# A change to a kernel

A Trainium2 kernel in Tile. Each change is traced through the code before it is run; then its result is given, and at the end why.

## The inputs

From the reference program:

~~~python
D_MODEL = 1024
BATCH = 1
SEQ = 512
DEPTH = 2
DA_HEADS = 4
DA_QK_DIM = 64
DA_V_DIM = 2 * DA_QK_DIM
DA_ROT_DIM = DA_QK_DIM // 4
ROPE_THETA = 500000.0
Q_BLOCK = 128
RET_HEADS = 4
RET_QK_DIM = 32
RET_V_DIM = 2 * RET_QK_DIM
RET_THETA = 10000.0
RET_CHUNK = 128
POOL_GROUPS = 4
POOL_DIM = 64
POOL_WINDOWS = (2, 4, 8, 16)
DA_WIDTH = DA_HEADS * DA_V_DIM
RET_WIDTH = RET_HEADS * RET_V_DIM
POOL_WIDTH = POOL_GROUPS * POOL_DIM
MIX_WIDTH = DA_WIDTH + RET_WIDTH + POOL_WIDTH
SPLIT_SIZES = (DA_HEADS * 2 * DA_QK_DIM, DA_HEADS * 2 * DA_QK_DIM, DA_WIDTH,
               RET_HEADS * RET_QK_DIM, RET_HEADS * RET_QK_DIM, RET_WIDTH, RET_WIDTH,
               POOL_WIDTH)
IN_WIDTH = 2560
D_FF = 2816
CONV_WIDTH = 3
EPS = 1e-6
HEAD_DIM = 64
N_HEADS_TOTAL = D_MODEL // HEAD_DIM
N_SB_HEADS = N_HEADS_TOTAL // 4
DIL_GROUPS = ((128, 1), (512, 4), (2048, 16))
N_DIL_GROUPS = len(DIL_GROUPS)
HEADS_PER_GROUP = (N_HEADS_TOTAL - N_SB_HEADS) // N_DIL_GROUPS
def setup_inputs(seed=0):
    out = dict(first_inputs(seed))
    for name, value in second_inputs(seed + 1).items():
        if name != "x":
            out[name + "_2"] = value
    return out
def setup_inputs(seed=0):
    import zlib
    import numpy as np
    out = dict(_drawn_inputs(seed))
    spreads = {}
    factors = {'norm_ffn1_2': 4.159, 'norm_mix_2': 3.731, 'norm_ffn2_2': 4.237}
    for name, (base, spread) in spreads.items():
        noise = np.random.default_rng([zlib.crc32(name.encode()), seed]).standard_normal(out[name].shape)
        drawn = base * np.exp(spread * noise) if base else spread * noise
        out[name] = __import__('jax').numpy.asarray(drawn.astype(out[name].dtype))
    for name, factor in factors.items():
        out[name] = (out[name] * factor).astype(out[name].dtype)
    return out
~~~

## The kernel

This version passes the check below. Parts that the changes do not touch are left out, as marked.

~~~python
import math
from contextlib import ExitStack
import ml_dtypes
import numpy as np
import concourse.bass as bass
import concourse.tile as tile
from concourse import mybir
from concourse._compat import with_exitstack
F32 = mybir.dt.float32
F32R = mybir.dt.float32r
BF = mybir.dt.bfloat16
AF = mybir.ActivationFunctionType
OP = mybir.AluOpType
AX = mybir.AxisListType.X
L = 2
D = 1024
T = 512
NT = T // 128
KD = D // 128
FF = 2816
KF = FF // 128
EPS = 1e-6
NEG = -1e30
CHUNK = 1024
MM3 = 640
STAGES = [(kind, l) for l in range(L) for kind in ("mix1", "mlp1")]
STAGES += [(kind, l) for l in range(L) for kind in ("ffn1", "mix2", "ffn2")]
MIX_ORDER = (0, 1, 4, 5, 6, 7, 2, 3)
N_CHUNKS = {"mix1": 20 + 8, "mlp1": 2 * KF + KF, "ffn1": 3 * KF, "ffn2": 3 * KF, "mix2": 40 + 4 + 8}
class Stream:
    def __init__(self, nc, raw_pool, split_pool, n_raw, n_split):
        self.nc, self.raw_pool, self.split_pool = nc, raw_pool, split_pool
        self.n_raw, self.n_split = n_raw, n_split
        self.specs, self.raw, self.parts = [], {}, {}
        self.loaded = self.split = self.taken = 0
        self.done = set()
        self.oldest = 0
    def load_ahead(self):
        while self.loaded < len(self.specs) and self.loaded - self.split < self.n_raw:
            t = self.raw_pool.tile([128, CHUNK], F32, name="wraw")
            self.nc.sync.dma_start(t, self.specs[self.loaded])
            self.raw[self.loaded] = t
            self.loaded += 1
    def split_ahead(self):
        while self.split < len(self.specs) and self.split - self.oldest < self.n_split:
            self.load_ahead()
            t = self.raw.pop(self.split)
            hi = self.split_pool.tile([128, CHUNK], F32R, name="whi")
            lo = self.split_pool.tile([128, CHUNK], F32R, name="wlo")
            self.nc.scalar.activation(hi, t, AF.Copy)
            self.nc.vector.tensor_sub(lo, t, hi.bitcast(F32))
            self.parts[self.split] = (hi, lo)
            self.split += 1
            self.load_ahead()
    def take(self):
        i = self.taken
        self.taken += 1
        self.split_ahead()
        return i, self.parts[i]
    def release(self, i):
        self.done.add(i)
        del self.parts[i]
        while self.oldest in self.done:
            self.done.remove(self.oldest)
            self.oldest += 1
        self.split_ahead()
class Background:
    def __init__(self):
        self.work, self.credit = [], 0.0
class Block:
    def __init__(self, tc, ctx, a, out):
        self.tc, self.nc, self.a, self.out = tc, tc.nc, a, out
        pool = lambda name, bufs=1, **kw: ctx.enter_context(tc.tile_pool(name=name, bufs=bufs, **kw))
        self.const = pool("const")
        self.keep = pool("keep")
        self.small = pool("small", 4)
        self.gains = pool("gains", 2)
        self.sq = pool("sq", 1)
        raw, parts = pool("wraw", 3), pool("wparts", 4)
        self.psum = pool("psum", 4, space=bass.MemoryType.PSUM)
        ctx.enter_context(tc.manual_schedule())
        self.st = Stream(self.nc, raw, parts, 3, 4)
        self.bg, self.side = Background(), Background()
        self.pending, self.clock = [], 0.0
        self.dense_tag = "a"
        self.n_half = 4
    def tick(self, ns):
        self.clock += ns
        while self.pending and self.pending[0][0] <= self.clock:
            self.pending.pop(0)[2]()
        for b in (self.bg, self.side):
            b.credit += ns
            while b.work and b.credit > 0:
                b.credit -= self.step(b)
            if not b.work:
                b.credit = min(b.credit, 0.0)
    @staticmethod
    def step(b):
        try:
            return next(b.work[0])
        except StopIteration:
            b.work.pop(0)
            return 0.0
    def until(self, ready):
        while not ready():
            for b in (self.bg, self.side):
                if b.work:
                    self.step(b)
    def drain(self):
        self.until(lambda: not self.bg.work and not self.side.work)
    def bank(self, tag, name):
        return self.psum.tile([128, 512], F32, name=name, tag=tag)
    def flip(self):
        self.dense_tag = "b" if self.dense_tag == "a" else "a"
    def split_to(self, hi, lo, src, copy_from=None):
        self.nc.scalar.activation(hi, src, AF.Copy)
        self.nc.vector.tensor_sub(lo, src, hi.bitcast(F32))
    def rstd(self, out, ss, n):
        w = ss.shape[-1]
        self.nc.gpsimd.tensor_scalar(out, ss, 1.0 / n, EPS, op0=OP.mult, op1=OP.add)
        self.nc.gpsimd.tensor_tensor(out, out, self.mhalf[:, :w], op=OP.pow)
    def load_gain(self, src):
        g = self.gains.tile([128, D], F32, name="gain")
        self.nc.sync.dma_start(g, bass.AP(tensor=src.tensor, offset=src.offset, ap=[[0, 128], [1, D]]))
        return g
    def mm3a(self, ps, w, h, first, last):
        mm = self.nc.tensor.matmul
        mm(ps, w[0], h[0], start=first, stop=False)
        mm(ps, w[0], h[1], start=False, stop=False)
        mm(ps, w[1], h[0], start=False, stop=last)
    def mm3b(self, ps, h, w, first, last):
        mm = self.nc.tensor.matmul
        mm(ps, h[0], w[0], start=first, stop=False)
        mm(ps, h[0], w[1], start=False, stop=False)
        mm(ps, h[1], w[0], start=False, stop=last)
    def square_sum(self, acc, src, scale=1.0):
        s = self.sq.tile([128, 512], BF, name="sqs")
        self.nc.scalar.activation(s, src, AF.Square, scale=scale, accum_out=acc)
    def x_ready(self, t, n, ss):
        self.square_sum(ss[:, n:n + 1], self.X[:, t, n * 512:(n + 1) * 512])
    def new_h(self):
        self.H = (self.keep.tile([128, KD, T], F32R, name="h_hi"), self.keep.tile([128, KD, T], F32R, name="h_lo"))
    def x_rstd(self, ss):
        r = self.small.tile([128, 2], F32, name="rs")
        self.nc.gpsimd.tensor_add(r[:, 0:1], ss[:, 0:1], ss[:, 1:2])
        self.rstd(r[:, 1:2], r[:, 0:1], D)
        return r[:, 1:2]
    def scaled_rows(self, t, r, gain):
        parts = []
        for n in range(2):
            xn = self.small.tile([128, 512], F32, name="xn", bufs=4)
            self.nc.vector.scalar_tensor_tensor(xn, self.X[:, t, n * 512:(n + 1) * 512], r,
                                                gain[:, n * 512:(n + 1) * 512], op0=OP.mult, op1=OP.mult)
            parts.append(xn)
        return parts
    def to_h(self, t, parts, tag):
        nc = self.nc
        for n in range(2):
            p = self.psum.tile([128, 4, 128], F32, name="ph", tag=tag)
            for j in range(4):
                nc.tensor.transpose(p[:, j, :], parts[n][:, j * 128:(j + 1) * 128], self.ident)
            hi = self.H[0][:, 4 * n:4 * n + 4, t * 128:(t + 1) * 128]
            lo = self.H[1][:, 4 * n:4 * n + 4, t * 128:(t + 1) * 128]
            self.split_to(hi, lo, p)
    def later(self, ns, t, f):
        self.pending.append((self.clock + ns, t, f))
        self.pending.sort(key=lambda x: x[0])
    def flush(self, t):
        while True:
            i = next((i for i, x in enumerate(self.pending) if x[1] <= t), None)
            if i is None:
                return
            self.pending.pop(i)[2]()
    def fm(self, evacs, halves=False):
        tag = self.dense_tag
        blocks = []
        n = self.n_half if halves else 0
        if halves and n < len(evacs):
            self.fm(evacs[:n], True)
            return self.fm(evacs[n:])
        groups = [evacs] if halves else [[e] for e in evacs]
        for group in groups:
            got = []
            for e in group:
                if not halves:
                    got.append((self.st.take(), self.bank(tag, "pa"), e))
            if halves:
                for h in range(2):
                    self.flush(2 * h + 1)
                    for j, e in enumerate(group):
                        if h == 0:
                            got.append((self.st.take(), self.bank(tag, "pa"), e))
                        (i, w), ps, _ = got[j]
                        c = slice(h * 256, (h + 1) * 256)
                        self.fm_block(ps, w, c, 256)
                        if h == 1:
                            self.st.release(i)
                            got[j][2](ps)
            else:
                for (i, w), ps, e in got:
                    self.fm_block(ps, w, slice(0, 512), 512)
                    self.st.release(i)
                    e(ps)
    def fm_block(self, ps, w, c, n):
        for k in range(KD):
            wk = [x[:, k * 128:(k + 1) * 128] for x in w]
            self.mm3a(ps[:, c], wk, [x[:, k, c] for x in self.H], k == 0, k == KD - 1)
            self.tick(MM3 * n / 512)
    def tm(self, nk, width, rows, evac, tag, tail=0):
        per = CHUNK // width
        n_chunks = nk // per
        head = max(0, n_chunks - tail)
        ps = [self.psum.tile([128, width], F32, name="pb", tag=tag) for _ in range(NT)]
        def one(w, k, t):
            j = k % per
            wk = [x[:, j * width:(j + 1) * width] for x in w]
            self.mm3b(ps[t], rows(k, t), wk, k == 0, k == nk - 1)
            self.tick(MM3 * width / 512)
        for c in range(head):
            i, w = self.st.take()
            for k in range(c * per, (c + 1) * per):
                for t in range(NT):
                    one(w, k, t)
            self.st.release(i)
        if head == n_chunks:
            for t in range(NT):
                evac(t, ps[t])
            return
        got = [self.st.take() for _ in range(head, n_chunks)]
        for t in range(NT):
            for c, (i, w) in enumerate(got):
                for k in range((head + c) * per, (head + c + 1) * per):
                    one(w, k, t)
                if t == NT - 1 and c < 1:
                    self.st.release(i)
            evac(t, ps[t])
        for i, w in got[1:]:
            self.st.release(i)
    def finish(self, nk, rows, gain, scale=None, post=None, final=False):
        nc = self.nc
        gain = self.load_gain(gain)
        post = post if post is None else self.load_gain(post)
        first, last = self.dense_tag, ("b" if self.dense_tag == "a" else "a")
        ss = [self.small.tile([128, 2], F32, name=f"ss{t}", tag="ss", bufs=8) for t in range(NT)]
        if post is not None:
            y0 = [None] * NT
            ys = [self.small.tile([128, 4], F32, name=f"ys{t}", tag="ss", bufs=8) for t in range(NT)]
        def part0(t, ps):
            if post is None:
                x = self.X[:, t, :512]
                nc.vector.scalar_tensor_tensor(x, ps, scale, x, op0=OP.mult, op1=OP.add)
                self.x_ready(t, 0, ss[t])
            else:
                y0[t] = ps
                self.square_sum(ys[t][:, 0:1], ps)
        def part1(t, ps):
            if post is None:
                x = self.X[:, t, 512:]
                nc.vector.scalar_tensor_tensor(x, ps, scale, x, op0=OP.mult, op1=OP.add)
                normed(t)
                return
            self.square_sum(ys[t][:, 1:2], ps)
            nc.gpsimd.tensor_add(ys[t][:, 2:3], ys[t][:, 0:1], ys[t][:, 1:2])
            self.rstd(ys[t][:, 3:4], ys[t][:, 2:3], D)
            def add():
                for n, src in ((0, y0[t]), (1, ps)):
                    x = self.X[:, t, n * 512:(n + 1) * 512]
                    nc.vector.scalar_tensor_tensor(src, src, ys[t][:, 3:4], post[:, n * 512:(n + 1) * 512],
                                                   op0=OP.mult, op1=OP.mult)
                    nc.vector.tensor_add(x, x, src)
                    if n == 0:
                        self.x_ready(t, 0, ss[t])
                normed(t)
            self.later(1600, t, add)
        def normed(t):
            self.x_ready(t, 1, ss[t])
            r = self.x_rstd(ss[t])
            def rows_of_h():
                parts = self.scaled_rows(t, r, gain)
                if final:
                    for n in range(2):
                        nc.sync.dma_start(self.out[0, t * 128:(t + 1) * 128, n * 512:(n + 1) * 512], parts[n])
                else:
                    self.later(1800 if t < NT - 1 else math.inf, t, lambda: self.to_h(t, parts, first))
            self.later(2300 if post is None else 4300, t, rows_of_h)
        self.tm(nk, 512, rows, part0, first)
        if not final:
            self.new_h()
        self.tm(nk, 512, rows, part1, last, tail=3 if post is None else 4)
        self.dense_tag = last
        self.n_half = 4
        if final:
            self.flush(NT)
    def begin(self, gain):
# ... lines 295 to 298 left out
        rows = {}
        def chain(t):
            ss = self.small.tile([128, 2], F32, name="ss", tag="ss", bufs=8)
            for n in range(2):
                self.x_ready(t, n, ss)
            rows[t] = self.scaled_rows(t, self.x_rstd(ss), gain)
        def turn(t):
            self.to_h(t, rows.pop(t), "b")
            if t + 2 < NT:
                chain(t + 2)
# ... lines 309 to 312 left out
    def mlp(self, conv, next_gain, final, post=None):
        nc = self.nc
        hid = (self.phase.tile([128, KF, T], F32R, name="hid_hi"), self.phase.tile([128, KF, T], F32R, name="hid_lo"))
        acts = {}
        def put(f, h):
            nc.scalar.activation(hid[0][:, f], h, AF.Copy)
            nc.vector.tensor_sub(hid[1][:, f], h, hid[0][:, f].bitcast(F32))
        def swiglu(i, ps):
            f, up = divmod(i, 2)
            if not up:
                g = self.phase.tile([128, 512], F32, name="act", bufs=3)
                nc.scalar.activation(g, ps, AF.Silu)
                acts[f] = g
            else:
                g = acts.pop(f)
                nc.vector.tensor_mul(g, g, ps)
                put(f, g)
        def conv_gelu(i, ps):
            f, val = divmod(i, 2)
            cw, cb = conv
            c = self.phase.tile([128, 512], F32, name="cv", tag="act", bufs=3)
# ... lines 334 to 347 left out
        self.flip()
        rows = lambda k, t: [x[:, k, t * 128:(t + 1) * 128] for x in hid]
        self.finish(KF, rows, next_gain, scale=0.5, post=post, final=final)
    def mlp1(self, l, next_gain, final):
        nc, a = self.nc, self.a
        cw = self.phase.tile([128, 3, 2 * KF], F32, name="cw")
        cb = self.phase.tile([128, 2 * KF], F32, name="cb")
        nc.sync.dma_start(cw, a["conv_w"][l])
        nc.sync.dma_start(cb, a["conv_b"][l])
        post = a["norm_mlp_post"][l]
        self.mlp((cw, cb), next_gain, final, post)
    def ffn(self, l, next_gain, final):
        self.mlp(None, next_gain, final)
    def scratch(self, name):
        return self.phase.tile([128, 512], F32, name=name, tag="scr", bufs=self.n_scr)
    def spare(self, name):
        return self.small.tile([128, 512], F32, name=name, tag="xn", bufs=4)
    def rope(self, out, ps, mask, cos, sin):
        nc = self.nc
        sh = self.scratch("sh")
        nc.vector.stream_shuffle(sh, ps, mask)
        nc.vector.tensor_mul(out, ps, cos)
        nc.gpsimd.tensor_mul(sh, sh, sin)
        nc.gpsimd.tensor_add(out, out, sh)
    ROPE16 = [i ^ 8 if i < 16 else i for i in range(32)]
    ROPE32 = [i ^ 16 for i in range(32)]
    def fm_parts(self, tag, bufs):
        return [self.phase.tile([128, T], F32R, name=f"{tag}_{s}", tag=tag, bufs=bufs) for s in ("hi", "lo")]
    def load_masks(self):
        self.bg_tag = "b" if self.dense_tag == "a" else "a"
        w = sum(n for _, n in BF_CONSTS)
        t = self.phase.tile([128, w], BF, name="masks")
        self.nc.gpsimd.dma_start(t, self.a["c_bf"])
        at = 0
        for name, width in BF_CONSTS:
            setattr(self, name, t[:, at:at + width])
            at += width
    def mix1(self, l, next_gain, final):
        nc, a, ph = self.nc, self.a, self.phase
        self.n_scr = 8
        lam_init = 0.8 - 0.6 * math.exp(-0.3 * l)
        load = nc.sync.dma_start
        rope_da = ph.tile([128, 2, T], F32, name="rope_da")
        load(rope_da, a["c_rope16"])
        rope_da = rope_da[:, 0], rope_da[:, 1]
        lams = self.scratch("lams")[:, :256].rearrange("p (a d) -> p a d", a=4)
        s = a["lambdas"][l]
        load(lams, bass.AP(tensor=s.tensor, offset=s.offset, ap=[[0, 128], [64, 4], [1, 64]]))
        cols = ph.tile([128, 8], F32, name="cols")
        load(cols, a["mix_cols"][l])
        pw = ph.tile([128, 2, 128], F32, name="pw")
        band = ph.tile([128, 4, 128], F32, name="band")
        bedge = ph.tile([128, 2, 4, 16], F32, name="bedge")
        rope_q, rope_k = [[self.scratch(f"rope_{s}{j}") for j in range(2)] for s in "qk"]
        def late_loads():
            load = nc.gpsimd.dma_start
            self.load_masks()
            for src, tabs in (("c_rope_rq", rope_q), ("c_rope_rk", rope_k)):
                for j in range(2):
                    load(tabs[j], a[src][:, j])
            nc.gpsimd.memset(pw, 0.0)
            for s in range(2):
                p = slice(64 * s, 64 * s + 64)
                load(pw[p, :, p], a["pool_w"][l, p])
            load(band, a["c_band"])
            load(bedge, a["c_bedge"])
        post = a["norm_mix_post"][l]
        lam = ph.tile([128, 8], F32, name="lam")
        neglam = lam[:, 5:6]
        def lambdas():
            nc.vector.tensor_mul(lams[:, 0], lams[:, 0], lams[:, 1])
            nc.vector.tensor_mul(lams[:, 2], lams[:, 2], lams[:, 3])
            nc.vector.reduce_sum(lam[:, 0:1], lams[:, 0], axis=AX)
            nc.vector.reduce_sum(lam[:, 1:2], lams[:, 2], axis=AX)
            nc.scalar.activation(lam[:, 2:4], lam[:, 0:2], AF.Exp)
            nc.vector.tensor_sub(lam[:, 4:5], lam[:, 3:4], lam[:, 2:3])
            nc.vector.tensor_scalar(lam[:, 5:6], lam[:, 4:5], -lam_init, None, op0=OP.add)
            nc.vector.tensor_scalar(cols[:, 0:1], cols[:, 0:1], 1.0 - lam_init, None, op0=OP.mult)
        fm = {}
        mix = {}
        v_da = ph.tile([128, NT, 512], F32, name="v_da")
        vg = ph.tile([128, NT, 512], F32, name="vg")
        u = ph.tile([128, NT, 256], F32, name="u")
        def to_fm(name, mask, tab):
            def evac(ps):
                fm[name] = ph.tile([128, T], F32, name="fm" + name, tag="fm", bufs=7)
                self.rope(fm[name], ps, mask, *tab)
            return evac
        def to_tm(dst):
            def evac(t, ps):
                nc.scalar.activation(dst[:, t], ps, AF.Copy)
            return evac
        h_rows = lambda k, t: [x[:, k, t * 128:(t + 1) * 128] for x in self.H]
        da = lambda n: to_fm(n, self.ROPE16, rope_da)
        dense = self.dense_tag
        self.fm([da("q0"), da("k0"), da("q1"), da("k1")], halves=True)
        late_loads()
        lambdas()
        self.tm(KD, 512, h_rows, to_tm(v_da), dense, tail=1)
        attend = lambda h: self.bg.work.append(self.diff_attention(h, fm, v_da, neglam, cols[:, 0:1], mix))
        attend((0, 1))
        self.fm([to_fm("qr", self.ROPE32, rope_q), to_fm("kr", self.ROPE32, rope_k)])
        self.tm(KD, 512, h_rows, to_tm(vg), dense, tail=1)
        self.side.work.append(self.retention(fm, vg, cols[:, 2:4], mix))
        self.fm([da("q2"), da("k2")])
        self.tm(KD, 256, h_rows, to_tm(u), dense, tail=1)
        self.side.work.append(self.pooling(u, band, bedge, pw, cols[:, 4:6], mix))
        self.fm([da("q3"), da("k3")])
        attend((2, 3))
        def rows(k, t):
            k = MIX_ORDER[k]
            self.until(lambda: k in mix)
            return [x[:, t * 128:(t + 1) * 128] for x in mix[k]]
        self.finish(KD, rows, next_gain, post=post, final=final)
    def diff_attention(self, heads, fm, v, neglam, gcol, mix):
        nc = self.nc
        units = [(h, t) for h in heads for t in range(NT)]
        raw, e, at, rec, o = {}, {}, {}, {}, {}
        def scores(h, t):
            n = 128 * (t + 1)
            q, k = fm[f"q{h}"], fm[f"k{h}"]
            if t == 0:
                rec[h] = self.small.tile([128, NT, 2], F32, name="rec", bufs=3)
            st = self.small.tile([128, 8], F32, name="st")
            es = []
            for m in range(2):
                p = slice(64 * m, 64 * m + 64)
                ps = self.bank(self.bg_tag, "psc")
                d = ps[:, n - 128:n]
                nc.tensor.matmul(d, self.ident_bf, self.causal_qk, start=True, stop=False, skip_group_check=True)
                nc.tensor.matmul(ps[:, :n], q[p, n - 128:n], k[p, :n], start=False, stop=True, skip_group_check=True)
                nc.vector.reduce_max(st[:, m:m + 1], ps[:, :n], axis=AX, negate=True)
                es.append((ps, self.scratch("e")))
            nc.vector.tensor_scalar(st[:, 2:4], st[:, 0:2], 0.125, None, op0=OP.mult)
            for m in range(2):
                ps, x = es[m]
                nc.scalar.activation(x[:, :n], ps[:, :n], AF.Exp, bias=st[:, 2 + m:3 + m], scale=0.125,
                                     accum_out=st[:, 4 + m:5 + m])
            raw[h, t] = es, st
        def weigh(h, t):
            n = 128 * (t + 1)
            es, st = raw.pop((h, t))
            r = rec[h][:, t]
            nc.vector.reciprocal(r, st[:, 4:6])
            nc.vector.scalar_tensor_tensor(st[:, 6:7], r[:, 1:2], st[:, 4:5], neglam, op0=OP.mult, op1=OP.mult)
            x0, x1 = es[0][1], es[1][1]
            nc.vector.scalar_tensor_tensor(x0[:, :n], x1[:, :n], st[:, 6:7], x0[:, :n], op0=OP.mult, op1=OP.add)
            e[h, t] = x0
        def turn(h, t):
            n = 128 * (t + 1)
            x = e.pop((h, t))
            ps = self.bank(self.bg_tag, "pat")
            for b in range(t + 1):
                nc.tensor.transpose(ps[:, b * 128:(b + 1) * 128], x[:, b * 128:(b + 1) * 128], self.ident)
            y = self.scratch("at")
            nc.scalar.activation(y[:, :n], ps[:, :n], AF.Copy)
            at[h, t] = y
        def values(h, t):
            y = at.pop((h, t))
            if t == 0:
                o[h] = self.psum.tile([128, NT, 128], F32, name="po", tag=self.bg_tag)
            for b in range(t + 1):
                nc.tensor.matmul(o[h][:, t], y[:, b * 128:(b + 1) * 128], v[:, b, h * 128:(h + 1) * 128],
                                 start=b == 0, stop=b == t)
        def norm(h):
            x = self.spare("on").rearrange("p (t d) -> p t d", t=NT)
            nc.vector.tensor_mul(x, o.pop(h), rec[h][:, :, 0:1].to_broadcast([128, NT, 128]))
            s = self.spare("osq").rearrange("p (t d) -> p t d", t=NT)
            nc.gpsimd.tensor_mul(s, x, x)
            ms = self.small.tile([128, 2, NT], F32, name="oms")
            nc.vector.reduce_sum(ms[:, 0], s, axis=AX)
            self.rstd(ms[:, 1], ms[:, 0], 128)
            nc.gpsimd.tensor_mul(x, x, ms[:, 1, :, None].to_broadcast([128, NT, 128]))
            return x
        def store(h, x):
            ps = self.bank(self.bg_tag, "pot")
            for t in range(NT):
                nc.tensor.transpose(ps[:, t * 128:(t + 1) * 128], x[:, t], self.ident)
            mix[h] = self.fm_parts("mix", 16)
            self.split_scaled(mix[h], ps, gcol)
        normed = {}
        for i in range(len(units) + 5):
            if i < len(units):
                scores(*units[i])
            if 1 <= i <= len(units):
                weigh(*units[i - 1])
                yield 1100
            if 2 <= i < len(units) + 2:
                turn(*units[i - 2])
                yield 1100
            if 3 <= i < len(units) + 3:
                h, t = units[i - 3]
                values(h, t)
                if t == NT - 1:
                    normed[h] = norm(h)
                yield 1100
            if i >= 5:
                h, t = units[i - 5]
                if t == NT - 1:
                    store(h, normed.pop(h))
    def split_scaled(self, dst, ps, col):
        nc = self.nc
        nc.scalar.activation(dst[0], ps, AF.Identity, bias=0.0, scale=col)
        nc.vector.scalar_tensor_tensor(dst[1], ps, col, dst[0].bitcast(F32), op0=OP.mult, op1=OP.subtract)
    def retention(self, fm, vg, gcols, mix):
        nc = self.nc
        mm = nc.tensor.matmul
        q, k = fm["qr"], fm["kr"]
        sg = vg[:, :, 256:]
        nc.scalar.activation(sg, sg, AF.Silu)
        kt = self.scratch("kt")
        ps = self.bank(self.bg_tag, "pkt")
        for b in range(NT):
            nc.tensor.transpose(ps[:, b * 128:(b + 1) * 128], k[:, b * 128:(b + 1) * 128], self.ident)
        nc.scalar.activation(kt, ps, AF.Copy)
        yield 1500
        sd = []
        for h in range(4):
            p = slice(32 * h, 32 * h + 32)
            ps = self.psum.tile([128, NT, 128], F32, name="prs", tag=self.bg_tag)
            for b in range(NT):
                c = slice(b * 128, (b + 1) * 128)
                mm(ps[:, b], k[p, c], q[p, c], start=True, stop=True)
            x = self.spare("sd").rearrange("p (b t) -> p b t", b=NT)
            nc.vector.tensor_mul(x, ps, self.keep_kq[:, None, :].to_broadcast([128, NT, 128]))
            sd.append(x)
            yield 1500
        state = []
        for t in range(NT - 1):
            pst = self.psum.tile([128, 4, 64], F32, name="pst", tag=self.bg_tag)
            mm(pst, kt[:, t * 128:(t + 1) * 128], vg[:, t, :256], start=True, stop=True)
            x = self.phase.tile([128, 4, 64], F32, name="state", bufs=3)
            nc.gpsimd.memset(x, 0.0)
            for h in range(4):
                p = slice(32 * h, 32 * h + 32)
# ... lines 583 to 589 left out
        for j in range(2):
            o = self.psum.tile([128, 2, 4, 64], F32, name="pr", tag=self.bg_tag)
# ... lines 592 to 599 left out
            st = self.small.tile([128, 4, 8], F32, name="rst", bufs=2)
# ... lines 601 to 615 left out
        for c in range(2):
# ... lines 617 to 623 left out
            yield 1000
    def pooling(self, u, band, bedge, pw, gcols, mix):
        nc = self.nc
        pooled = []
        for c in range(2):
            ps = self.bank(self.bg_tag, "ppl")
            for s in range(2):
                g = 2 * c + s
                p = slice(64 * s, 64 * s + 64)
                for b in range(NT):
                    src = u[:, b, g * 64:(g + 1) * 64]
                    nc.tensor.matmul(ps[p, b * 128:(b + 1) * 128], src, band[:, g],
                                     start=b == 0, stop=True, skip_group_check=True)
                for b in range(NT):
                    src = u[:, max(b - 1, 0), g * 64:(g + 1) * 64]
                    nc.tensor.matmul(ps[p, b * 128:b * 128 + 16], src, bedge[:, int(b > 0), g],
                                     start=False, stop=True, skip_group_check=True)
                yield 2000
            x = self.scratch("pl")
            nc.scalar.activation(x, ps, AF.Copy)
            pooled.append(x)
        for c in range(2):
            ps = self.bank(self.bg_tag, "ppy")
            nc.tensor.matmul(ps, pw[:, c], pooled[c], start=True, stop=True)
            parts = self.fm_parts("mix", 16)
            self.split_scaled(parts, ps, gcols[:, c:c + 1])
            mix[6 + c] = parts
            yield 2000
    def mix2(self, l, next_gain, final):
        nc, a, ph = self.nc, self.a, self.phase
        self.n_scr = 8
        load = nc.gpsimd.dma_start
        self.load_masks()
        tri = ph.tile([128, 2, 128], F32, name="tri")
        load(tri, a["c_tri"])
        self.neg_tri, self.neg_ones = tri[:, 0], tri[:, 1]
        rope = ph.tile([128, 2, T], F32, name="rope")
        load(rope, a["c_rope16"])
        nc.scalar.preload_act_table_set("natural_log_exp_and_others")
        v = ph.tile([128, NT, 6, 3, 64], F32, name="v")
        nc.gpsimd.memset(v[:, :, :, 1], 1.0)
        v_sb = ph.tile([128, NT, 256], F32, name="v_sb")
        fm = {}
        new_fm = lambda name: ph.tile([128, T], F32, name="fm" + name, tag="fm", bufs=17)
        def dil(name):
            def evac(ps):
                fm[name] = new_fm(name)
                self.rope(fm[name], ps, self.ROPE16, rope[:, 0], rope[:, 1])
            return evac
        def plain(name, scale):
            def evac(ps):
                fm[name] = new_fm(name)
                nc.scalar.activation(fm[name], ps, AF.Copy, scale=scale)
            return evac
        def v_rows(g):
            def rows(k, t):
                return [self.tokens(x[:, k], g, t) for x in self.H]
            return rows
        def to_v(g):
            def evac(t, ps):
                nc.scalar.activation(v[:, t, 2 * g:2 * g + 2, 0::2], ps.rearrange("p (a b d) -> p a b d", a=2, b=2), AF.Copy)
            return evac
        def to_vsb(t, ps):
            nc.scalar.activation(v_sb[:, t], ps, AF.Copy)
        o_dil = (ph.tile([128, 2, T], F32R, name="od_hi"), ph.tile([128, 2, T], F32R, name="od_lo"))
        o_sb = (ph.tile([128, 2, T], F32R, name="os_hi"), ph.tile([128, 2, T], F32R, name="os_lo"))
# ... lines 690 to 695 left out
        self.fm([dil(n) for n in ("q1", "q3", "q5", "k1", "k3", "k5")])
        self.bg.work.append(self.dilated(1, fm, v, o_dil))
        self.fm([plain("sq0", 0.125), plain("sq1", 0.125), plain("sk0", 1.0), plain("sk1", 1.0)])
        self.tm(KD, 256, v_rows(0), to_vsb, tag, tail=1)
# ... lines 700 to 723 left out
        rows = lambda k, t: [x[:, t * 128:(t + 1) * 128] for x in y[k]]
        self.finish(KD, rows, next_gain, scale=1.0, final=final)
    @staticmethod
    def tokens(x, g, t):
        return x[:, t::4] if g else x[:, t * 128:(t + 1) * 128]
    def dilated(self, half, fm, v, o_dil):
        nc = self.nc
        done = {}
        for s in range(2):
# ... lines 733 to 736 left out
            mx = self.small.tile([128, 3, 4], F32, name="mx", bufs=2)
# ... lines 738 to 740 left out
            ps = self.psum.tile([128, 2, 256], F32, name="pm0", tag=self.bg_tag)
# ... lines 742 to 745 left out
            ps = self.psum.tile([128, 3, 128], F32, name="pm1", tag=self.bg_tag)
# ... lines 747 to 753 left out
            for g, mask in ((1, self.causal_qk), (2, self.resid_qk)):
                ps = self.psum.tile([128, 4, 128], F32, name="pm2", tag=self.bg_tag)
# ... lines 756 to 788 left out
            for g, mask in ((1, self.causal_kq), (2, self.resid_kq)):
                def fill(g=g, mask=mask):
                    ps = self.psum.tile([128, 4, 128], F32, name="pst", tag=self.bg_tag)
                    mm(ps, self.ident_bf, mask[:, None, :].to_broadcast([128, 4, 128]), True)
                    for t in range(NT):
                        mm(ps[:, t], self.tokens(k[g], g, t), self.tokens(q[g], g, t), False)
                    x = self.scratch("es").rearrange("p (t i) -> p t i", t=4)
                    nc.vector.tensor_sub(x, ps, m.rearrange("p (i t) -> p t i", t=4))
                    nc.scalar.activation(x, x, AF.Exp, scale=0.125)
                    return [(x[:, t], t, g, None) for t in range(NT)]
# ... lines 799 to 825 left out
    def stick(self, fm, v, o_sb):
# ... lines 827 to 829 left out
        for h in range(4):
# ... lines 831 to 853 left out
            for b in range(NT):
                n = T - 128 * b
                x = self.scratch("sw")
                nc.scalar.activation(x[:, :n], z[b], AF.Exp)
                w.append(x[:, :n])
            yield 5000
            if s == 0:
                po = self.bank(self.bg_tag, "pos")
            for b in range(NT):
                mm(po[p, b * 128:], v[:, b, h * 64:(h + 1) * 64], w[b], b == 0)
            if s == 1:
                self.split_to(o_sb[0][:, c], o_sb[1][:, c], po)
            yield 1000
GAIN = {"mix1": "norm_mix_pre", "mlp1": "norm_mlp_pre", "ffn1": "norm_ffn1_2", "mix2": "norm_mix_2", "ffn2": "norm_ffn2_2"}
@with_exitstack
def body(ctx, tc, a, out, stages):
    nc = tc.nc
    B = Block(tc, ctx, a, out)
    for kind, l in stages:
        B.st.specs += [a["w_" + kind][l, i] for i in range(N_CHUNKS[kind])]
    B.ident = B.const.tile([128, 128], F32, name="ident")
    nc.sync.dma_start(B.ident, a["c_ident"])
    B.mhalf = B.const.tile([128, 8], F32, name="mhalf")
    nc.vector.memset(B.mhalf, -0.5)
    B.X = B.const.tile([128, NT, D], F32, name="X")
    gains = [a[GAIN[kind]][l] for kind, l in stages] + [a["norm_final_2"]]
    B.begin(B.load_gain(gains[0]))
    for i, (kind, l) in enumerate(stages):
        with tc.tile_pool(name=f"ph{i}", bufs=1) as B.phase:
            f = B.ffn if kind in ("ffn1", "ffn2") else getattr(B, kind)
            f(l, gains[i + 1], i == len(stages) - 1)
BF_CONSTS = [("ident_bf", 128), ("causal_qk", 128), ("resid_qk", 128), ("window_qk", 256),
             ("causal_kq", 128), ("resid_kq", 128), ("window_kq", 256), ("strict_kq", 128), ("keep_kq", 128)]
def constants():
    c = {}
    i = np.arange(128)
    c["c_ident"] = np.eye(128, dtype=np.float32)
    q, k = i[:, None], i[None, :]
    masked = lambda ok: np.where(ok, 0.0, NEG)
    causal = masked(k <= q)
    resid = masked((k <= q) & (k % 4 == q % 4))
    window = np.concatenate([masked(k >= q), causal], axis=1)
    window_t = np.concatenate([causal.T, masked(k >= q).T], axis=1)
    strict_t = masked(k < q).T
    c["c_bf"] = np.concatenate([np.eye(128), causal, resid, window, causal.T, resid.T, window_t, strict_t,
                                 (k <= q).T],
                               axis=1).astype(ml_dtypes.bfloat16)
    c["c_tri"] = np.stack([-(q >= k).astype(np.float32), -np.ones((128, 128), np.float32)], axis=1)
    def rope(head, rot, theta):
        half = rot // 2
        inv = np.float32(theta) ** (-np.arange(0, rot, 2, dtype=np.float32) / np.float32(rot))
        ang = (np.arange(T, dtype=np.float32)[None, :] * inv.astype(np.float32)[:, None]).astype(np.float32)
        cos, sin = np.cos(ang.astype(np.float64)), np.sin(ang.astype(np.float64))
        tab = np.zeros((128, 2, T))
        tab[:, 0] = 1.0
        for p in range(128):
            d = p % head
            if d < rot:
                tab[p, 0] = cos[d % half]
                tab[p, 1] = -sin[d % half] if d < half else sin[d % half]
        return tab.astype(np.float32)
    c["c_rope16"] = rope(64, 16, 500000.0)
    r = rope(32, 32, 10000.0).astype(np.float64)
    gamma = (1.0 - 2.0 ** (-5.0 - np.arange(4)))[i // 32, None, None]
    t = np.arange(T)[None, None, :]
    c["c_rope_rq"] = (r * gamma ** t).astype(np.float32)
    c["c_rope_rk"] = (r * gamma ** -t.astype(np.float64) * 32 ** -0.5).astype(np.float32)
    band = np.zeros((128, 4, 128))
    edge = np.zeros((128, 2, 4, 16))
    for g, w in enumerate((2, 4, 8, 16)):
        for t in range(128):
            band[max(0, t - w + 1):t + 1, g, t] = 1.0 / w
            band[t, g, t] -= 1.0
        for t in range(w - 1):
            edge[:t + 1, 0, g, t] = 1.0 / (t + 1) - 1.0 / w
            edge[128 + t - w + 1:, 1, g, t] = 1.0 / w
    c["c_band"], c["c_bedge"] = band.astype(np.float32), edge.astype(np.float32)
    return c
def tiles_a(w):
    n = w.shape[2] // 128
    return w.reshape(L, KD, 128, n, 128).transpose(0, 3, 2, 1, 4).reshape(L, n, 128, CHUNK)
def tiles_b(w, width):
    per = CHUNK // width
    k, n = w.shape[1] // (128 * per), w.shape[2] // width
    return w.reshape(L, k, per, 128, n, width).transpose(0, 4, 1, 3, 2, 5).reshape(L, n * k, 128, CHUNK)
def arrange(inp):
    a = {}
    for name in ("x", "norm_mix_pre", "norm_mix_post", "norm_mlp_pre", "norm_mlp_post", "norm_ffn1_2", "norm_mix_2", "norm_ffn2_2", "norm_final_2"):
        a[name] = np.ascontiguousarray(inp[name])
    a["lambdas"] = np.stack([inp["lambda_" + n] for n in ("q1", "k1", "q2", "k2")], axis=1)
    w = inp["w_in"]
    fa = tiles_a(w)
    pair = lambda h: [fa[:, h:h + 1], fa[:, 4 + h:5 + h]]
    order = pair(0) + pair(1) + [tiles_b(w[:, :, 1024:1536], 512), fa[:, 12:14], tiles_b(w[:, :, 1792:2304], 512)]
    order += pair(2) + [tiles_b(w[:, :, 2304:], 256)] + pair(3)
    w_out = inp["w_out"].reshape(L, KD, 128, D)[:, MIX_ORDER].reshape(L, D, D)
    a["w_mix1"] = np.concatenate(order + [tiles_b(w_out, 512)], axis=1)
    def pairs(g, u):
        return np.stack([tiles_a(g), tiles_a(u)], axis=2).reshape(L, 2 * KF, 128, CHUNK)
    up = inp["w_up"]
    a["w_mlp1"] = np.concatenate([pairs(up[:, :, :FF], up[:, :, FF:]), tiles_b(inp["w_down"], 512)], axis=1)
    for n in ("1", "2"):
        a["w_ffn" + n] = np.concatenate([pairs(inp[f"ffn{n}_w_gate_2"], inp[f"ffn{n}_w_up_2"]),
                                         tiles_b(inp[f"ffn{n}_w_down_2"], 512)], axis=1)
    w = inp["w_in_2"]
    fa, order = tiles_a(w), []
    take = lambda n: order.append(fa[:, n:n + 1])
    for n in (0, 2, 4, 6, 8, 10):
        take(n)
    order += [tiles_b(w[:, :, 1536 + 256 * g:1792 + 256 * g], 256) for g in range(3)]
    for n in (1, 3, 5, 7, 9, 11, 18, 19, 20, 21):
        take(n)
    order.append(tiles_b(w[:, :, 2816:3072], 256))
    for n in range(24, 40):
        take(n)
    both = np.stack([inp["w_proj_dil_2"], inp["w_proj_sb_2"]], axis=1).reshape(L, 2, 2, 128, 4, 2, 128)
    order.append(both.transpose(0, 4, 3, 5, 1, 2, 6).reshape(L, 4, 128, CHUNK))
    a["w_mix2"] = np.concatenate(order + [tiles_b(inp["w_out_2"], 512)], axis=1)
    cw = inp["conv_w"].reshape(L, 3, 2, KF, 128).transpose(0, 4, 1, 3, 2)
    a["conv_w"] = np.ascontiguousarray(cw).reshape(L, 128, 3, 2 * KF)
    cb = inp["conv_b"].reshape(L, 2, KF, 128).transpose(0, 3, 2, 1)
    a["conv_b"] = np.ascontiguousarray(cb).reshape(L, 128, 2 * KF)
    cols = np.zeros((L, 128, 8), np.float32)
    cols[:, :, 0] = inp["diff_subln"]
    cols[:, :, 2:4] = inp["ret_norm"].reshape(L, 2, 128).transpose(0, 2, 1)
# ... lines 979 to 984 left out
def kernel(**inputs):
    import concourse.bacc as bacc
    from concourse.bass_utils import run_bass_kernel_spmd
    arrays = arrange({k: np.asarray(v) for k, v in inputs.items()})
    nc = bacc.Bacc("TRN2", target_bir_lowering=False, num_devices=1)
    a = {name: nc.dram_tensor(name, x.shape, mybir.dt.from_np(x.dtype), kind="ExternalInput").ap()
         for name, x in arrays.items()}
    out = nc.dram_tensor("out", (1, T, D), F32, kind="ExternalOutput").ap()
    with tile.TileContext(nc) as tc:
        body(tc, a, out, STAGES)
    r = run_bass_kernel_spmd(nc, [arrays], core_ids=[0])
    return r.results[0]["out"]
~~~

## The check

Each version is built for the chip and then run in the instruction-level simulator with its race detector on. The run must end, and the outputs must be finite and agree with the reference within bounds. A version can fail by a data race, a semaphore race, a deadlock, NaN or inf, wrong values, a read of memory that it has not written, or a refusal by the build. The simulator fills memory that was never written with NaN and refuses most reads of bytes that still belong to an earlier tile. Tile gives a tile its slot at its first write; tiles of one tag take their slots in the order in which the code first writes them, while other ready work may be reordered; a deadlock over slots is found when the kernel is built. The race detector takes semaphore waits and drains, with what follows from them, as order. Queue order serves between TensorE's matmuls and transposes, except in the row-tile case below; on another engine it does not order a compute instruction's write after an earlier compute instruction's read, whatever the distance. It also counts as data races, when nothing orders them, two engines on one PSUM bank and 32-partition quadrant, reads included; two matmuls from different row tiles of one tiling mode into one bank and quadrant; and two Pool instructions in which different Q7 cores both read or both write the same 16 partitions, the cores being counted from each operand's start partition. A wait on an engine's compute instruction covers its earlier compute instructions. Most reads of SBUF or PSUM bytes last written under another tensor's name are refused, padding included.

## Change 1, to the kernel above

~~~diff
--- before.py
+++ after.py
@@ -25,7 +25,7 @@
 MM3 = 640
 STAGES = [(kind, l) for l in range(L) for kind in ("mix1", "mlp1")]
 STAGES += [(kind, l) for l in range(L) for kind in ("ffn1", "mix2", "ffn2")]
-MIX_ORDER = (0, 1, 4, 5, 6, 7, 2, 3)
+MIX_ORDER = (4, 5, 6, 7, 0, 1, 2, 3)
 N_CHUNKS = {"mix1": 20 + 8, "mlp1": 2 * KF + KF, "ffn1": 3 * KF, "ffn2": 3 * KF, "mix2": 40 + 4 + 8}
 class Stream:
     def __init__(self, nc, raw_pool, split_pool, n_raw, n_split):
@@ -206,7 +206,7 @@
             wk = [x[:, k * 128:(k + 1) * 128] for x in w]
             self.mm3a(ps[:, c], wk, [x[:, k, c] for x in self.H], k == 0, k == KD - 1)
             self.tick(MM3 * n / 512)
-    def tm(self, nk, width, rows, evac, tag, tail=0):
+    def tm(self, nk, width, rows, evac, tag, tail=0, opens=False):
         per = CHUNK // width
         n_chunks = nk // per
         head = max(0, n_chunks - tail)
@@ -228,6 +228,8 @@
             return
         got = [self.st.take() for _ in range(head, n_chunks)]
         for t in range(NT):
+            if opens:
+                self.flush(max(1, t))
             for c, (i, w) in enumerate(got):
                 for k in range((head + c) * per, (head + c + 1) * per):
                     one(w, k, t)
@@ -440,29 +442,30 @@
         h_rows = lambda k, t: [x[:, k, t * 128:(t + 1) * 128] for x in self.H]
         da = lambda n: to_fm(n, self.ROPE16, rope_da)
         dense = self.dense_tag
-        self.fm([da("q0"), da("k0"), da("q1"), da("k1")], halves=True)
+        def to_vg(t, ps):
+            nc.scalar.activation(vg[:, t, :256], ps[:, :256], AF.Copy)
+            nc.scalar.activation(vg[:, t, 256:], ps[:, 256:], AF.Silu)
+        self.tm(KD, 512, h_rows, to_vg, dense, tail=4, opens=True)
         late_loads()
         lambdas()
         self.tm(KD, 512, h_rows, to_tm(v_da), dense, tail=1)
-        attend = lambda h: self.bg.work.append(self.diff_attention(h, fm, v_da, neglam, cols[:, 0:1], mix))
-        attend((0, 1))
-        self.fm([to_fm("qr", self.ROPE32, rope_q), to_fm("kr", self.ROPE32, rope_k)])
-        self.tm(KD, 512, h_rows, to_tm(vg), dense, tail=1)
+        self.fm([da("q0"), da("k0")])
+        self.bg.work.append(self.diff_attention(fm, v_da, neglam, cols[:, 0:1], mix))
+        self.fm([da("q1"), da("k1"), to_fm("qr", self.ROPE32, rope_q), to_fm("kr", self.ROPE32, rope_k)])
         self.side.work.append(self.retention(fm, vg, cols[:, 2:4], mix))
         self.fm([da("q2"), da("k2")])
         self.tm(KD, 256, h_rows, to_tm(u), dense, tail=1)
         self.side.work.append(self.pooling(u, band, bedge, pw, cols[:, 4:6], mix))
         self.fm([da("q3"), da("k3")])
-        attend((2, 3))
         def rows(k, t):
             k = MIX_ORDER[k]
             self.until(lambda: k in mix)
             return [x[:, t * 128:(t + 1) * 128] for x in mix[k]]
         self.finish(KD, rows, next_gain, post=post, final=final)
-    def diff_attention(self, heads, fm, v, neglam, gcol, mix):
+    def diff_attention(self, fm, v, neglam, gcol, mix):
         nc = self.nc
-        units = [(h, t) for h in heads for t in range(NT)]
-        raw, e, at, rec, o = {}, {}, {}, {}, {}
+        units = [(h, t) for h in range(4) for t in range(NT)]
+        raw, e, at, rec, o, oms = {}, {}, {}, {}, {}, {}
         def scores(h, t):
             n = 128 * (t + 1)
             q, k = fm[f"q{h}"], fm[f"k{h}"]
@@ -506,18 +509,20 @@
             y = at.pop((h, t))
             if t == 0:
                 o[h] = self.psum.tile([128, NT, 128], F32, name="po", tag=self.bg_tag)
+                oms[h] = self.small.tile([128, 3, NT], F32, name="oms")
             for b in range(t + 1):
                 nc.tensor.matmul(o[h][:, t], y[:, b * 128:(b + 1) * 128], v[:, b, h * 128:(h + 1) * 128],
                                  start=b == 0, stop=b == t)
+            s = self.sq.tile([128, 512], BF, name="sqs")
+            nc.scalar.activation(s[:, :128], o[h][:, t], AF.Square, scale=rec[h][:, t, 0:1],
+                                 accum_out=oms[h][:, 0, t:t + 1])
+            if t == NT - 1:
+                self.rstd(oms[h][:, 1], oms[h][:, 0], 128)
         def norm(h):
+            m = oms.pop(h)
+            nc.vector.tensor_mul(m[:, 2], m[:, 1], rec[h][:, :, 0])
             x = self.spare("on").rearrange("p (t d) -> p t d", t=NT)
-            nc.vector.tensor_mul(x, o.pop(h), rec[h][:, :, 0:1].to_broadcast([128, NT, 128]))
-            s = self.spare("osq").rearrange("p (t d) -> p t d", t=NT)
-            nc.gpsimd.tensor_mul(s, x, x)
-            ms = self.small.tile([128, 2, NT], F32, name="oms")
-            nc.vector.reduce_sum(ms[:, 0], s, axis=AX)
-            self.rstd(ms[:, 1], ms[:, 0], 128)
-            nc.gpsimd.tensor_mul(x, x, ms[:, 1, :, None].to_broadcast([128, NT, 128]))
+            nc.vector.tensor_mul(x, o.pop(h), m[:, 2, :, None].to_broadcast([128, NT, 128]))
             return x
         def store(h, x):
             ps = self.bank(self.bg_tag, "pot")
@@ -528,23 +533,24 @@
         normed = {}
         for i in range(len(units) + 5):
             if i < len(units):
+                while f"k{units[i][0]}" not in fm:
+                    yield 500
                 scores(*units[i])
             if 1 <= i <= len(units):
                 weigh(*units[i - 1])
-                yield 1100
+                yield 1300
             if 2 <= i < len(units) + 2:
                 turn(*units[i - 2])
-                yield 1100
+                yield 1300
             if 3 <= i < len(units) + 3:
-                h, t = units[i - 3]
-                values(h, t)
-                if t == NT - 1:
-                    normed[h] = norm(h)
-                yield 1100
-            if i >= 5:
-                h, t = units[i - 5]
-                if t == NT - 1:
-                    store(h, normed.pop(h))
+                values(*units[i - 3])
+                yield 1300
+            if 4 <= i < len(units) + 4 and units[i - 4][1] == NT - 1:
+                h = units[i - 4][0]
+                normed[h] = norm(h)
+            if 5 <= i < len(units) + 5 and units[i - 5][1] == NT - 1:
+                h = units[i - 5][0]
+                store(h, normed.pop(h))
     def split_scaled(self, dst, ps, col):
         nc = self.nc
         nc.scalar.activation(dst[0], ps, AF.Identity, bias=0.0, scale=col)
@@ -554,7 +560,6 @@
         mm = nc.tensor.matmul
         q, k = fm["qr"], fm["kr"]
         sg = vg[:, :, 256:]
-        nc.scalar.activation(sg, sg, AF.Silu)
         kt = self.scratch("kt")
         ps = self.bank(self.bg_tag, "pkt")
         for b in range(NT):
@@ -944,8 +949,8 @@
     w = inp["w_in"]
     fa = tiles_a(w)
     pair = lambda h: [fa[:, h:h + 1], fa[:, 4 + h:5 + h]]
-    order = pair(0) + pair(1) + [tiles_b(w[:, :, 1024:1536], 512), fa[:, 12:14], tiles_b(w[:, :, 1792:2304], 512)]
-    order += pair(2) + [tiles_b(w[:, :, 2304:], 256)] + pair(3)
+    order = [tiles_b(w[:, :, 1792:2304], 512), tiles_b(w[:, :, 1024:1536], 512)]
+    order += pair(0) + pair(1) + [fa[:, 12:14]] + pair(2) + [tiles_b(w[:, :, 2304:], 256)] + pair(3)
     w_out = inp["w_out"].reshape(L, KD, 128, D)[:, MIX_ORDER].reshape(L, D, D)
     a["w_mix1"] = np.concatenate(order + [tiles_b(w_out, 512)], axis=1)
     def pairs(g, u):
~~~

### Trace

1. Hunks in order.
- `MIX_ORDER` becomes (4,5,6,7,0,1,2,3). It feeds `rows` and the `w_out` permutation.
- `tm` gains `opens`, which calls `self.flush(max(1, t))` before each `t`.
- `mix1` opens with the vg product (`to_vg`: Copy on columns 0-255, Silu on 256-511, `tail=4`). Then come late loads, v_da, q0/k0, one attention generator, q1/k1/qr/kr, retention, q2/k2, u, pooling, q3/k3.
- `diff_attention` covers 16 units. `oms` is [128,3,4], filled per tile by a ScalarE Square with `accum_out`.
- `norm` drops the `osq` spare and moves one iteration later. Steps cost 1300, and scores wait with `while f"k{...}" not in fm: yield 500`.
- Retention loses its Silu. `arrange` reorders `w_mix1`.

2. Weight order. The stream takes vg(4), v(4), q0 k0 q1 k1, qr kr, q2 k2, u(2), q3 k3: 4+4+4+2+2+2+2 = 20, the old first term. `arrange` concatenates exactly this order. `w_out` and `rows` both use the new `MIX_ORDER`. This closes.

3. Does the opening `tm` hold too many chunks? KD=8 and per=2 give n_chunks=4 and head=0. Four takes match four split buffers, and `split - oldest < 4` permits all four. Chunk 0 is released at t=3, the others after the loop.

4. Is H ready? At t=0, `flush(1)` runs every pending item of rows 0 and 1 to the end, since each callback appends its successor with the same t. t=2 and t=3 flush their own rows, the infinite-time `to_h` of row 3 included. With a `post`, the previous stage's banks of this tag are freed by `add`, which the same flushes emit before ps[t] is written. The registration inside `begin` is left out; no conclusion rests on it.

5. Numerics of the norm. `Square(scale=rec)` accumulates the sum of (o·rec)² over 128 columns. `rstd` gives its inverse root mean square, and `m[:,2] = m[:,1]*rec` multiplies o. This equals the old result. PSUM is read by ScalarE and VectorE only; Pool touches `oms` in SBUF. Columns 0..3 of `oms[:,0]` are all written before `rstd` at t=3. The Silu moved into `to_vg` covers the same half of vg. All close.

6. "fm" tag, 7 slots. Tile 8 is k2 and needs q0 freed by scores(0,3), emitted long before. k3 (tile 10) can reuse q1 after scores(1,3). This closes.

7. PSUM background tag, 4 banks. `values(h+1,0)` now writes a second `po` before `norm(h)` frees the first. Scores and `pat` banks are released by ScalarE work emitted earlier, so two `po`, one retention bank and one transient fit. Hidden retention lines could add to this, but nothing printed breaks it.

8. "xn" tag: `spare` has `bufs=4`. Retention appends four `sd` spares and keeps all of them (`sd.append(x)`) until its output loop. Attention's `on` uses the same tag, held from `norm(h)` to `store(h)`. Can both be open? The ticks decide.

9. Ticks of 640 counted from the attention append: q1 is 1-8, k1 9-16, qr 17-24, kr 25-32, q2 33-40, k2 41-48. k2's evacuation, which sets `fm["k2"]`, follows tick 48.
Attention: i=1 takes one step, i=2 two, i=3 three. The seventh comes at tick 13 (8320 − 7800 = 520), where k1 is missing; 500s are yielded. At tick 17 credit is 580 and i=4 begins. Iterations 4 to 7 take 12 steps of 1300. The next resumes when 580+640m > 15600, so m=24, tick 41. That resume runs `norm(0)` (units[7-4] is (0,3)), writing `on`. Then i=8 finds k2 missing and yields.

10. Retention is appended after tick 32. Steps of 1500: `kt` at tick 33, sd0 at 35, sd1 at 37, sd2 at 40, then 42 for sd3 (credits 640, 420, 200, 620, 400). First-write order in "xn" is sd0, sd1, sd2, on(0), sd3. The fifth tile finds four live ones.

11. Who frees a slot for sd3? on(0) is freed by the transposes in `store(0)`, emitted in iteration 8 after `scores(2,0)`, `turn` and `values`. `scores(2,0)` reads k2, and k2's `stream_shuffle` and `tensor_mul` are VectorE work emitted after sd3's `tensor_mul`, also VectorE. sd0 to sd2 are freed only by retention's output matmuls. Those lines are left out, but each `pr` tile is [128,2,4,64], two token blocks for all four heads, so the last read of sd0 follows first reads of sd3.
The ring: VectorE at sd3 waits for TensorE at store(0); TensorE at `scores(2,0)` waits for k2, behind sd3 on VectorE. Under `tc.manual_schedule()` the code order stands on each engine, and the Trainium skill gives VectorE's queue as strict FIFO.

12. Could the old version have the same overlap? There retention began after qr, kr and vg, 10240+20480 = 30720 ns after the append. `norm(1)` came at the 27th step, and `store(1)` at the 28th, near 27·1100 = 29700 ns. All `on`/`osq` spares were handed back just before retention. Heads 2 and 3 were appended after q2, k2, u, q3, k3, another 30720 ns. The two users never overlapped, so the new order removes a real separation.

13. Could reordering rescue it? Only if k2's rope work passes the blocked sd3 write on VectorE, or store(0) passes scores(2,0) on TensorE. Manual scheduling makes that unlikely, though its exact rule is not printed.

14. Scratch, 8 slots, with four rope tables held through qr and two of them through kr: attention needs four more, and each wait is met by `weigh`, `turn` or `values` on another engine whose inputs exist. No earlier cycle is shown.

15. Weighing: data, layouts and norms agree. The one fault found is the slot cycle on "xn" between sd3, on(0) and k2, fixed by tick counts and so present in every build of mix1. The forecast is a deadlock over slots, found when the kernel is built.

Verdict before the run: it deadlocks (chance of passing: 20 in 100).

### Result

The version deadlocked.

~~~text
DeadlockException: Deadlock detected!
Tile sh_754 (needed by I-755, InstStreamShuffle from kernel.py::370) is waiting for a slot of tag 'scr' of pool 'ph0' (bufs=8); all of that tag's slots are held by at_719, e_652, e_685, e_690, rope_k0_134, rope_k1_135, rope_q0_132, rope_q1_133.
Tile wraw_833 (needed by I-834, InstDMACopy from kernel.py::41) is waiting for a slot of tag 'wraw' (without tag= or offset=, a tile's tag is its name) of pool 'wraw' (bufs=3); all of that tag's slots are held by wraw_597, wraw_704, wraw_751.
If the tiles on a line above must be live at the same time, raise bufs= for their tag or give some of them another tag.
  line 998, in kernel: with tile.TileContext(nc) as tc:
~~~

## Trying a fix

`sh_754` is the rope tile of k1, kept out of the 8 `scr` slots. Four hold the rope tables, live until qr and kr. With 1300-cost steps, iteration 3 is emitted by tick 11; iteration 4 then yields for k1 before `weigh(0, 3)`, `turn(0, 2)` and `values(0, 1)`. It thus holds `e_685` and `e_690` of (0,3), `e_652` of (0,2) and `at_719` of (0,1). Their releases follow k1's shuffle or the scores that read k1. The `while` guard set this off; step 14 missed it. The repair finishes the older units before waiting, which costs no SBUF, unlike more bufs. Step 10's "xn" overlap is a second such trap, since `on` can also meet four live `sd` tiles; `on` moves to scratch.

~~~diff
--- before.py
+++ after.py
@@ -522,5 +522,5 @@
             m = oms.pop(h)
             nc.vector.tensor_mul(m[:, 2], m[:, 1], rec[h][:, :, 0])
-            x = self.spare("on").rearrange("p (t d) -> p t d", t=NT)
+            x = self.scratch("on").rearrange("p (t d) -> p t d", t=NT)
             nc.vector.tensor_mul(x, o.pop(h), m[:, 2, :, None].to_broadcast([128, NT, 128]))
             return x
@@ -533,8 +533,4 @@
         normed = {}
         for i in range(len(units) + 5):
-            if i < len(units):
-                while f"k{units[i][0]}" not in fm:
-                    yield 500
-                scores(*units[i])
             if 1 <= i <= len(units):
                 weigh(*units[i - 1])
@@ -545,5 +541,4 @@
             if 3 <= i < len(units) + 3:
                 values(*units[i - 3])
-                yield 1300
             if 4 <= i < len(units) + 4 and units[i - 4][1] == NT - 1:
                 h = units[i - 4][0]
@@ -552,4 +547,9 @@
                 h = units[i - 5][0]
                 store(h, normed.pop(h))
+            if i < len(units):
+                while f"k{units[i][0]}" not in fm:
+                    yield 500
+                scores(*units[i])
+            yield 1300
     def split_scaled(self, dst, ps, col):
         nc = self.nc
~~~

At a guard only the newest weighted tile and one `at` tile stay live, so four rope tables leave two slots for `sh`. Scores then raise attention to four, which fits. The store of `on` precedes the guard, and "xn" is left to retention. After kr, attention with `on` needs at most five of eight scratch slots. The left-out retention lines may hold further scratch tiles or PSUM banks beside attention; that overlap is the main risk. Chance of passing: 66 in 100.

The patched version passed the check.

The run confirms that the "scr" cycle is gone; the patched version was not run on a chip. The patch cures the fault for the check. It gives up distance: scores now come one step before their own `weigh`, not three. "finishes the older units" overstates: unit (0,3) is weighed but not turned when the guard is reached. Moving `on` was not tested alone, and its fit beside retention guessed at left-out lines.

## Why change 1 failed

The deciding rule comes from the check: slots go out at the first write, in code order within a tag. That each engine also keeps code order under `tc.manual_schedule()` is the trace's reading; the exact rule is not printed, but the holders in the message agree with it. A generator that parks with slots must not need an operand whose own production needs one of them, when their releases themselves wait for that operand. The earlier kernel was protected because `attend((0, 1))` came only after k0, k1 and v_da, and heads 2 and 3 likewise after k3, so no generator waited for a k.

On a chip. The build stops while the instructions are being ordered, so no program exists and nothing reaches a chip.

The trace in hindsight. Right outcome, wrong cause: the trace blamed tag "xn" with sd3, on(0) and k2. Step 9 decided the real case, placing the stop for k1 at tick 13, but it was not applied to "scr".

Step 14 is false: "each wait is met by `weigh`, `turn` or `values` on another engine whose inputs exist". `weigh` is VectorE, as `sh` is, and the others follow scores(1,0), which lacks k1. Step 12 is false: "`norm(1)` came at the 27th step"; it is the 24th. `store(1)` came at the 25th, not the 28th, so "27·1100 = 29700" should be 24·1100 = 26400. Heads 0 and 1 had thus still handed back their spares before retention began; that retention ended before heads 2 and 3 rests partly on left-out lines.

The "xn" cycle of steps 10 and 11 was never the one reported. The patched version takes `on` from scratch and stores it before the wait for k2, so it lacks that cycle, and its pass does not show whether the cycle alone would have stopped the build.

To carry over. When a background generator is made to start before all its operands exist, list the slots it holds at each point where it waits, and check that producing the awaited operand can still get every slot it needs, either from those left free or from releases that do not themselves wait for that operand.
